# A change to a kernel

A Trainium2 kernel in raw Bass. Each change is traced through the code before it is run; then its result is given, and at the end why.

## The inputs

From the reference program:

~~~python
D_MODEL = 1024
BATCH = 1
SEQ = 1024
DEPTH = 1
N_MIXERS = 2
EPS = 1e-6
GDN_QK_HEADS = 8
GDN_V_HEADS = 16
GDN_HEAD_DIM = 128
GDN_CONV = 4
GDN_CHUNK = 64
GDN_QK_W = GDN_QK_HEADS * GDN_HEAD_DIM
GDN_V_W = GDN_V_HEADS * GDN_HEAD_DIM
GDN_CONV_W = 2 * GDN_QK_W + GDN_V_W
GDN_IN = GDN_CONV_W + GDN_V_W + 2 * GDN_V_HEADS
NSA_HEADS = 16
NSA_GROUPS = 4
NSA_HPG = NSA_HEADS // NSA_GROUPS
NSA_HEAD_DIM = 64
NSA_CMP_LEN = 32
NSA_CMP_STRIDE = 16
NSA_SLC_LEN = 64
NSA_TOP_K = 8
NSA_WINDOW = 512
NSA_QBLOCK = 128
NSA_Q_W = NSA_HEADS * NSA_HEAD_DIM
NSA_KV_W = NSA_GROUPS * NSA_HEAD_DIM
NSA_IN = 2 * NSA_Q_W + 6 * NSA_KV_W + 3 * NSA_HEADS
REL_BUCKETS = 32
REL_MAX_DIST = 128
NEG_INF = -1e30
N_HEADS_A = 4
HEAD_DIM_A = 64
W_A = N_HEADS_A * 2 * HEAD_DIM_A
N_HEADS_B = 4
HEAD_DIM_B = D_MODEL // 8
W_B = N_HEADS_B * HEAD_DIM_B
CONV_W = 4
Q_BLOCK = 128
MLSTM_CHUNK = 64
N_IN = 4 * W_A + 5 * W_B + 2 * N_HEADS_B + 2 * D_MODEL
_drawn_inputs = setup_inputs
def setup_inputs(seed=0):
    out = dict(first_inputs(seed))
    for name, value in second_inputs(seed + 1).items():
        if name != "x":
            out[name + "_2"] = value
    return out
def setup_inputs(seed=0):
    import zlib
    import numpy as np
    out = dict(_drawn_inputs(seed))
    spreads = {}
    factors = {'ada_b': 3.06}
    for name, (base, spread) in spreads.items():
        noise = np.random.default_rng([zlib.crc32(name.encode()), seed]).standard_normal(out[name].shape)
        drawn = base * np.exp(spread * noise) if base else spread * noise
        out[name] = jnp.asarray(drawn.astype(out[name].dtype))
    for name, factor in factors.items():
        out[name] = (out[name] * factor).astype(out[name].dtype)
    return out
~~~

## The kernel

This version passes the check below. Parts that the changes do not touch are left out, as marked.

~~~python
from contextlib import ExitStack
import numpy as np
import concourse.bass as bass
from concourse import mybir
F32 = mybir.dt.float32
F32R = mybir.dt.float32r
ALU = mybir.AluOpType
ACT = mybir.ActivationFunctionType
AX = mybir.AxisListType.X
P = 128
D = 1024
T = 1024
KD = D // P
# ... lines 14 to 16 left out
QK_HEADS = 8
V_HEADS = 16
DH = 128
BLK = 32
# ... lines 21 to 23 left out
HA, DA = 4, 64
HB = 4
TAPS = 4
# ... lines 27 to 30 left out
    shape = list(ap.shape)
    shape[axis] = n
    return ap.broadcast_to(shape)
def stage_norm(nc, ctx, io, keep):
    own = ExitStack()
    with own:
        def sb(name, shape, dt=F32):
            return own.enter_context(nc.sbuf_tensor(name, shape, dt))
        def ps(name):
            return own.enter_context(nc.psum_tensor(name, [P, HALF], F32))
        sem = nc.alloc_semaphore
        RING = 3
        x_sb = sb("x_sb", [P, KD, T])
# ... lines 44 to 59 stand in the diff
        x_in = [sem(f"a_x_in{i}") for i in range(KD)]
        ada_in = [sem(f"a_ada_in{i}") for i in range(RING)]
# ... lines 62 to 66 left out
        ss_done = sem("a_ss_done")
# ... lines 68 to 70 left out
        gacc_done = sem("a_gacc_done")
# ... lines 72 to 80 left out
        def sync(sp, first_weights, next_weights, constants):
            sp.dma_start(cond[:], io["c"].broadcast_to([P, D])).then_inc(cond_in, 16)
            for dst, src in ((keep["ones"], io["ones"]), (keep["ident"], io["ident"])):
                sp.dma_start(dst[:], src).then_inc(const_in, 16)
            for k in range(KD):
                sp.dma_start(x_sb[:, k, :], io["xT"][:, k, :]).then_inc(x_in[k], 16)
            for dst, src in ((ada_b, io["ada_b"]), (g_col, io["norm_g"])):
                sp.dma_start(dst[:], src).then_inc(small_in, 16)
            first_weights(0)
            for k in range(KD):
                if k >= RING:
                    sp.wait_ge(mod_done, 2 * (k - RING + 1))
                sp.dma_start(ada[:, k % RING, :, :], io["ada_w"][k]).then_inc(ada_in[k % RING], 16)
                if k == 1:
                    first_weights(1)
# ... lines 96 to 101 stand in the diff
        def scalar(act):
            act.wait_ge(cond_in, 16)
            nc.scalar.activation(cond[:], cond[:], ACT.Silu).then_inc(cond_done, 1)
            for k in range(KD):
                act.wait_ge(x_in[k], 16)
                if k >= 4:
                    act.wait_ge(ss_done, (k - 4) // 2 + 1)
                nc.scalar.activation(sq[:, k % 4, :], x_sb[:, k, :], ACT.Square).then_inc(sq_done, 1)
            nc.scalar.preload_act_table_set(EXP_LN)
            act.wait_ge(ss_done, KD // 2)
            act.wait_ge(eps_set, 1)
            for i in range(2):
                nc.scalar.activation(rinv[:, i * HALF:(i + 1) * HALF], ps_ss[i][:], ACT.Ln,
                                     scale=1.0 / D, bias=keep["eps"][:, 0:1]).then_inc(ln_done, 1)
            act.wait_ge(ln_done, 2)
            nc.scalar.activation(rinv[:], rinv[:], ACT.Exp, scale=-0.5).then_inc(rinv_done, 1)
            for k in range(KD):
# ... lines 119 to 122 left out
                nc.scalar.activation(h[:, k % 3, :], x_sb[:, k, :], ACT.Identity,
                                     scale=gain[:, k:k + 1], bias=mod[:, k:k + 1]).then_inc(h_done, 1)
                act.wait_ge(h_done, k + 1)
                nc.scalar.activation(h_hi[:, k, :], h[:, k % 3, :], ACT.Copy).then_inc(hi_done, 1)
        def tensor(pe, pieces):
            pe.wait_ge(const_in, 32)
            for j in range(KD // 2):
# ... lines 130 to 133 left out
                last.then_inc(ss_done, 1)
# ... lines 135 to 141 left out
        def vector(dve, split):
            def modulation(k):
                dve.wait_ge(ada_in[k % RING], 16 * (k // RING + 1))
                for q in range(2):
                    weigh(ada[:, k % RING, q, :], q * KD + k).then_inc(acc_done, 1)
            def modulate(k):
                dve.wait_ge(acc_done, 2 * k + 2)
                nc.vector.tensor_tensor(mod[:, k:k + 1], sums[:, k:k + 1], ada_b[:, k:k + 1], ALU.add).then_inc(mod_done, 1)
                nc.vector.tensor_scalar(gain[:, k:k + 1], sums[:, KD + k:KD + k + 1], scale_b[:, k:k + 1], g_col[:, k:k + 1],
                                        ALU.add, ALU.mult).then_inc(mod_done, 1)
            def normed(k):
                dve.wait_ge(rinv_done, 1)
                nc.vector.tensor_tensor(x_sb[:, k, :], x_sb[:, k, :], rinv[:], ALU.mult).then_inc(xn_done, 1)
# ... lines 155 to 173 left out
            for k in range(1, KD):
                modulation(k)
                normed(k)
                modulate(k)
# ... lines 178 to 188 stand in the diff
            "vector_gate": vector_gate, "gate_set": gate_made}
N_CONV = [4] * QK_HEADS + [0]
Z_SHARE = (0, 2, 2, 1, 2, 1, 2, 1, 5)
CARRIED = (3, 5, 7)
JOB_AT = [1 + sum(N_CONV[:i]) + sum(Z_SHARE[:i]) for i in range(QK_HEADS + 2)]
SLOTS = NT + 2
AHEAD = 10
def plan(i):
    halves = [(j, h) for j in range(N_CONV[i] + Z_SHARE[i]) for h in range(2)]
    if i in CARRIED:
# ... lines 199 to 202 left out
    out, behind = [], []
# ... lines 204 to 221 left out
    def send(n):
        nonlocal sent, behind
        for _ in range(min(n, len(slices) - sent)):
            s = slices[sent]
            if s[2:] == (0, 1):
                out.append(("split", s[1]))
            elif s[2:] == (0, 2):
                out.append(("weights", s[1]))
            out.append(s)
            sent += 1
            behind = [(n - 1, x) for n, x in behind]
            out.extend(x for n, x in sorted(behind, key=lambda e: e[0]) if n <= 0)
            behind = [(n, x) for n, x in behind if n > 0]
            if s[3] == KD - 1:
                finish(s)
    g = i - 1
# ... lines 238 to 258 stand in the diff
    ahead = i < QK_HEADS
    out.append(("lanes_in",))
    send(AHEAD - sent)
    for q in range(LANE_STEPS):
        out.append(("lane", q))
        send(5)
        if ahead and q == 2:
            out.append(("bcast", i))
    out.extend([("lanes_out",), ("diag_in",)])
    send(len(slices) - 16 - sent)
# ... lines 269 to 275 left out
    for c in range(NT):
        b, odd = c // 2, c % 2
        out.append(("read", c))
        if ahead and odd:
            out.append(("gram", i, b))
            if b:
                out.extend([("vmul", i, b - 1), ("kmul", i, b - 1)])
        elif ahead and c:
            out.extend([("vcols", i, b - 1), ("kcols", i, b - 1), ("grammul", i, b - 1)])
        out.append(("solve", c))
        if ahead and not odd:
            out.append(("dexp", i, b) if b else ("edge", i))
        out.append(("write", c))
        if ahead and odd and b < 3:
            out.append(("decay", i, b + 1))
    if ahead:
        out.extend([("grammul", i, 3), ("vcols", i, 3), ("kcols", i, 3), ("reset", i), ("vmul", i, 3), ("kmul", i, 3),
# ... lines 293 to 298 stand in the diff
        def sb(name, shape, dt=F32):
            return own.enter_context(nc.sbuf_tensor(name, shape, dt))
        def ps(name):
            return own.enter_context(nc.psum_tensor(name, [P, HALF], F32))
        sem = nc.alloc_semaphore
        h_hi, h_lo, ident, ones = keep["h_hi"], keep["h_lo"], keep["ident"], keep["ones"]
        w_raw, w_hi, w_lo, tri, conv_w, adt = (keep[n] for n in ("w_raw", "w_hi", "w_lo", "tri", "conv_w", "adt"))
        pre = sb("pre", [P, 2, TAPS - 1 + T])
# ... lines 307 to 310 left out
        gam = sb("gam", [P, SLOTS, 2, P])
# ... lines 312 to 314 left out
        U = sb("U", [P, NT, 2, P])
# ... lines 316 to 318 left out
        TD = sb("TD", [P, 2 * NT, 2 * BLK])
# ... lines 320 to 322 left out
        S = sb("S", [P, 2, P])
# ... lines 324 to 332 left out
        p_job = [ps("p_job0"), ps("p_job1")]
        p_mone, p_mtwo, p_turn, p_pre = ps("p_mone"), ps("p_mtwo"), ps("p_turn"), ps("p_pre")
# ... lines 335 to 339 left out
        N_IT = QK_HEADS + 1
        N_JOBS = JOB_AT[-1]
        plans = [plan(i) for i in range(N_IT)]
        cst = sem("b_cst")
        w_in = sem("b_w_in"); w_hi_done = sem("b_w_hi"); w_lo_done = sem("b_w_lo")
        half_done = sem("b_half"); evac_done = sem("b_evac"); conv_step = sem("b_conv")
# ... lines 346 to 348 left out
        g_act = sem("b_gact"); g_dve = sem("b_gdve"); g_pe = sem("b_gpe"); g_out = sem("b_gout")
# ... lines 350 to 353 left out
        v_ready = sem("b_vr"); vb_done = sem("b_vb"); k_ready = sem("b_kr"); kd_done = sem("b_kd")
        relayed = sem("b_relay"); al_in = sem("b_alin"); eye_in = sem("b_eyein"); lane_done = sem("b_lane")
        turned = sem("b_turned"); ul_out = sem("b_ulout"); diag_in = sem("b_diag"); u_zero = sem("b_uzero")
# ... lines 357 to 363 left out
        Uu = U[:].rearrange("p c a t -> p (c a) t")
        atu = at[:].rearrange("p c a t -> p (c a) t")
        TL = AL
        def job(i, j):
            return JOB_AT[i] + j
# ... lines 369 to 373 left out
            return gam[:, slot(i, 2 * b):slot(i, 2 * b) + 2]
# ... lines 375 to 385 stand in the diff
        def blk(n):
# ... lines 387 to 389 left out
        with nc.Block() as block:
            @block.sync
            def _(sp):
# ... lines 393 to 396 left out
                def constants():
                    for dst, src in ((tri[:], io["tri"]), (conv_w[:], io["conv_w"]),
                                     (adt[32:48, 0:2], io["adt"])):
                        sp.dma_start(dst, src).then_inc(cst, 16)
                norm["sync"](sp, load, lambda: load(2), constants)
                for i in range(N_IT):
                    g = i - 1
                    for s in plans[i]:
# ... lines 405 to 445 left out
                        elif s[0] == "diag_in":
                            if g >= 1:
                                sp.wait_ge(solve_ready, 2 * NT * g)
                            else:
                                sp.wait_ge(u_zero, 2)
# ... lines 451 to 458 left out
                        elif s[0] == "zstore":
                            J = job(i, s[1])
                            sp.wait_ge(evac_done, 2 * J + 2)
                            sp.dma_start(io["z_scr"][z_head(i, s[1])], pre[:, J % 2, TAPS - 1:]
# ... lines 463 to 469 left out
                    sp.wait_ge(z_stored[q], 16 * V_HEADS // 2)
# ... lines 471 to 482 stand in the diff
                            pool.wait_ge(diff_done, 4 * i + b + 1)
# ... lines 484 to 504 left out
            def _(act):
                def evac(J, h, func=ACT.Copy):
                    act.wait_ge(half_done, 2 * J + h + 1)
                    nc.scalar.activation(pre[:, J % 2, TAPS - 1 + h * HALF:TAPS - 1 + (h + 1) * HALF], job_bank(J, h)[:],
                                         func).then_inc(evac_done, 1)
# ... lines 510 to 516 stand in the diff
                act.wait_ge(pad_set, 8)
                evac(0, 0)
                evac(0, 1)
                act.wait_ge(evac_done, 2)
                nc.scalar.activation(gt0[0:48, :], pre[0:48, 0, TAPS - 1:], ACT.Identity, scale=adt[0:48, 2:3],
# ... lines 522 to 531 left out
                nc.scalar.activation(grow[0:16, :], gt0[0:16, :], ACT.Exp, scale=-1.0).then_inc(g_act, 1)
                for i in range(N_IT):
                    g = i - 1
                    for s in plans[i]:
                        if s[0] == "evac":
# ... lines 537 to 540 left out
                            if h == 0:
                                if J == 2:
                                    act.wait_ge(g_act, 2)
                                elif J > 2:
                                    it, jt = before(J - 2)
                                    if jt < N_CONV[it]:
                                        act.wait_ge(conv_step, 16 * it + 4 * (jt + 1))
                                    else:
                                        act.wait_ge(z_stored[z_head(it, jt) % 2], 16 * (z_head(it, jt) // 2 + 1))
                            evac(J, h, ACT.Copy if 0 <= j < N_CONV[i] else ACT.Silu)
                        elif s[0] == "gcols":
                            act.wait_ge(g_pe, 1)
                            nc.scalar.activation(cols[:].rearrange("p a b -> p (a b)"), p_turn[:], ACT.Copy
# ... lines 554 to 560 stand in the diff
                                act.wait_ge(gram_ready, 4 * i)
# ... lines 562 to 568 left out
                        elif s[0] == "silu":
                            j = s[1]
                            act.wait_ge(conv_step, 16 * i + 4 * (j + 1))
                            nc.scalar.activation(conv_dst(i, j), conv_dst(i, j), ACT.Silu).then_inc(silu_done, 1)
                        elif s[0] == "nsquare":
                            w, h = s[1:]
                            m = 4 * i + 2 * w + h
                            src = (qv[:, 0, :] if w == 0 else kT[:, i % 2, :])[:, h * HALF:(h + 1) * HALF]
# ... lines 577 to 584 stand in the diff
                        elif s[0] == "norm":
                            w, h = s[1:]
# ... lines 587 to 594 left out
                            nc.scalar.activation(nrm[m % 2], nrm[m % 2], ACT.Exp, scale=-0.5,
# ... lines 596 to 617 left out
                        elif s[0] == "merge":
# ... lines 619 to 624 left out
                            elif q == 1:
                                nc.scalar.activation(TD[32:64, :, 0:BLK], grid(p_turn, 32, 64, BLK, 0, 16),
                                                     ACT.Copy, scale=-1.0).then_inc(merge_act, 1)
                                nc.scalar.activation(Uu[0:32, :, 32:64], grid(p_turn, 0, 32, BLK, 0, 16),
                                                     ACT.Copy, scale=-1.0).then_inc(merge_act, 1)
# ... lines 630 to 632 left out
                            else:
                                nc.scalar.activation(Uu[0:64, 0:8, 64:128], grid(p_turn, 0, 64, 2 * BLK, 0, 8),
                                                     ACT.Copy, scale=-1.0).then_inc(merge_act, 1)
# ... lines 636 to 651 left out
            def _(pe):
                def piece(J, h, k):
                    if h == 0 and k == 0:
                        pe.wait_ge(w_lo_done, J + 1)
                    if k == 0 and J >= 2:
# ... lines 657 to 664 stand in the diff
                    last = nc.tensor.matmul(bank, lo, h_hi[:, k, cut], start=False, stop=(k == KD - 1))
                    if k == KD - 1:
# ... lines 667 to 671 left out
                norm["tensor"](pe, first_pieces)
                for i in range(N_IT):
                    g = i - 1
                    for s in plans[i]:
                        if s[0] == "slice":
                            if job(i, s[1]) > 1:
                                piece(job(i, s[1]), s[2], s[3])
                        elif s[0] == "gcols":
# ... lines 680 to 682 left out
                                last = nc.tensor.transpose(p_turn[:, 64 * t:64 * (t + 1)],
                                                           grow[0:64, t * P:(t + 1) * P], ident[0:64, 0:64])
# ... lines 685 to 691 stand in the diff
                            if i >= 1:
                                pe.wait_ge(gram_used, 8 * i)
# ... lines 694 to 721 left out
                        elif s[0] == "kcols":
                            p, b = s[1:]
                            pe.wait_ge(nmul, 4 * (p + 1))
                            if b >= 1:
                                pe.wait_ge(kd_done, 4 * p + b)
                            elif p >= 1:
                                pe.wait_ge(evac_done, 2 * JOB_AT[p + 1] - (p + 1 in CARRIED))
# ... lines 729 to 783 left out
                        elif s[0] == "write":
# ... lines 785 to 787 left out
                            pe.wait_ge(kd_done, 4 * (g + 1))
# ... lines 789 to 799 left out
            def _(dve):
# ... lines 801 to 808 left out
                norm["vector"](dve, split)
                for q in range(2):
                    nc.vector.memset(pre[:, q, 0:TAPS - 1], 0.0).then_inc(pad_set, 1)
# ... lines 812 to 817 left out
                split(2)
# ... lines 819 to 825 stand in the diff
                nc.vector.scalar_tensor_tensor(gt1[0:48, :], gt0[0:48, :], -1.0, gt0[0:48, :],
                                               ALU.mult, ALU.min).then_inc(g_dve, 1)
                for q in range(1, TAPS):
                    tap(0, 0, q)
# ... lines 830 to 841 left out
                for i in range(N_IT):
                    g = i - 1
                    for s in plans[i]:
# ... lines 845 to 855 stand in the diff
                            m = 4 * i + 2 * w + h
# ... lines 857 to 872 left out
                        elif s[0] == "edge":
                            p = s[1]
                            dve.wait_ge(rows_in, 64 * (p + 1))
                            if p >= 1:
                                dve.wait_ge(kd_done, 4 * p)
# ... lines 878 to 983 left out
def stage_out(nc, io, keep, own):
    if True:
        def sb(name, shape, dt=F32):
            return own.enter_context(nc.sbuf_tensor(name, shape, dt))
        sem = nc.alloc_semaphore
# ... lines 989 to 992 left out
        x1 = sb("x1", [P, KD, T])
# ... lines 994 to 999 left out
        sq = sb("sq3", [P, 2, T])
        sq_hi, sq_lo = (part[:, V_HEADS - KD - 4:V_HEADS - KD - 2, :] for part in (y2_hi, y2_lo))
        ones_r = sb("ones_r", [P, P], F32R)
        rinv = sb("rinv3", [P, T])
# ... lines 1004 to 1020 left out
        cst = sem("c_cst"); x_in = sem("c_x"); o_in = [sem(f"c_o{q}") for q in range(3)]; z_in = [sem(f"c_z{q}") for q in range(3)]
        sq_done = sem("c_sq"); sqhi_done = sem("c_sqhi"); sqlo_done = sem("c_sqlo"); ones_set = sem("c_ones"); ss_done = sem("c_ss"); ln_done = sem("c_ln"); rinv_done = sem("c_rinv")
# ... lines 1023 to 1029 left out
        def sync(sp, next_load):
# ... lines 1031 to 1044 left out
            for dst, src in ((nw, io["norm_w"]), (fg, io["final_g"]), (np_col, io["norm_pre"])):
                sp.dma_start(dst[:], src).then_inc(cst, 16)
            for m in range(len(steps)):
                if m < V_HEADS:
                    if m >= 3:
                        sp.wait_ge(ylo_done, m - 2)
# ... lines 1051 to 1059 stand in the diff
                if k == first_ch[2]:
                    next_load(1)
                sp.wait_ge(bank_used, 2 * (k + 1))
                sp.dma_start(io["x1_scr"][k], x1[:, k, :]).then_inc(x1_out, 16)
# ... lines 1064 to 1067 left out
        def scalar(act):
            def squares(k):
                act.wait_ge(both_set, 5)
                act.wait_ge(bank_used, 2 * (k + 1))
                for r in range(2):
                    if 2 <= k < KD - 1:
                        act.wait_ge(added, 2 * (k - 2) + r + 1)
                    elif k < 2:
                        act.wait_ge(ylo_done, V_HEADS)
                        act.wait_ge(ss_done, V_HEADS)
                    dst = total[:, r, :] if k == 0 else zb[:, r, :] if k == KD - 1 else sq[:, r, :]
                    nc.scalar.activation(dst, x1[:, k, :], ACT.Square,
                                         scale=(1.0 if r else both[:, k:k + 1])).then_inc(sq2, 1)
            nc.scalar.preload_act_table_set(EXP_LN)
            def square(n):
                act.wait_ge(o_in[n % 3], 16 * (n // 3 + 1))
                if n >= 2:
                    act.wait_ge(ss_done, n - 1)
                nc.scalar.activation(sq[:, n % 2, :], ob[:, n % 3, :], ACT.Square).then_inc(sq_done, 1)
                act.wait_ge(sq_done, n + 1)
                nc.scalar.activation(sq_hi[:, n % 2, :], sq[:, n % 2, :], ACT.Copy).then_inc(sqhi_done, 1)
# ... lines 1089 to 1093 left out
            nc.scalar.activation(both[:], both[:], ACT.Exp, scale=0.5).then_inc(both_set, 1)
            for n in range(V_HEADS):
                act.wait_ge(ss_done, n + 1)
                if n >= 1:
                    act.wait_ge(y_done, n)
                for i in range(2):
                    nc.scalar.activation(rinv[:, i * HALF:(i + 1) * HALF], p_ss[i][:], ACT.Ln,
                                         scale=1.0 / DH, bias=eps[:, 0:1]).then_inc(ln_done, 1)
                act.wait_ge(ln_done, 2 * n + 2)
                nc.scalar.activation(rinv[:], rinv[:], ACT.Exp, scale=-0.5).then_inc(rinv_done, 1)
# ... lines 1104 to 1133 left out
        def tensor(pe, next_pieces):
            def sums(n):
                pe.wait_ge(sqlo_done, n + 1)
                if n >= 1:
                    pe.wait_ge(ln_done, 2 * n)
                for i in range(2):
                    cut = slice(i * HALF, (i + 1) * HALF)
                    nc.tensor.matmul(p_ss[i][:], ones_r[:], sq_hi[:, n % 2, cut], start=True, stop=False)
                    last = nc.tensor.matmul(p_ss[i][:], ones_r[:], sq_lo[:, n % 2, cut], start=False, stop=True)
                last.then_inc(ss_done, 1)
# ... lines 1144 to 1146 left out
            def final_sums(r, part):
# ... lines 1148 to 1153 left out
                else:
                    pe.wait_ge(sq2, 2 * (KD - 3 + part) + r + 1)
# ... lines 1156 to 1185 left out
            for k in range(KD):
                if k == 4:
                    pe.wait_ge(ri2, 2)
                    for t in range(NT):
                        last = nc.tensor.transpose(p_ss[t // 4][:, (t % 4) * P:(t % 4 + 1) * P],
                                                   rinv[:, t * P:(t + 1) * P], ident[:])
                    last.then_inc(rt_ready, 1)
                pe.wait_ge(hlo, k + 1)
                next_pieces(k)
# ... lines 1195 to 1201 stand in the diff
                        cut = slice(i * HALF, (i + 1) * HALF)
                        nc.vector.scalar_tensor_tensor(x1[:, ch, cut], p_out[2 * c + i][:],
                                                       keep["gate"][:, ch:ch + 1], x1[:, ch, cut],
# ... lines 1205 to 1232 left out
            def low_square(n):
                dve.wait_ge(sqhi_done, n + 1)
                if n >= 2:
                    dve.wait_ge(ss_done, n - 1)
                nc.vector.tensor_tensor(sq_lo[:, n % 2, :], sq[:, n % 2, :], sq_hi[:, n % 2, :].bitcast(F32),
                                        ALU.subtract).then_inc(sqlo_done, 1)
            dve.wait_ge(cst, 48)
# ... lines 1240 to 1287 left out
MIX_GATES = ("za", "ob", "zb")
GATE_SHARE = (0, 2, 2, 2, 6)
def mix_jobs():
    gates = [(name, head) for head in range(HB) for name in MIX_GATES]
# ... lines 1292 to 1294 left out
        out.append(([(name, i) for name in MIX_INPUTS] if i < HB else []) + gates[at:at + n])
# ... lines 1296 to 1300 left out
def mix_plan(i):
    recurs = i > 0
    slices = [("slice", MIX_AT[job], h, k) for job in MIX_JOBS[i] for h in range(2) for k in range(KD)]
    steps, behind = [], []
# ... lines 1305 to 1331 left out
    def send(upto):
        nonlocal sent, behind
        while sent < min(upto, len(slices)):
            s = slices[sent]
            if s[2:] == (0, 2):
                out.append(("weights", s[1]))
            out.append(s)
            sent += 1
            behind = [(n - 1, x) for n, x in behind]
            out.extend(x for n, x in behind if n <= 0)
            behind = [(n, x) for n, x in behind if n > 0]
            if s[3] == KD - 1:
                out.append(("evac", s[1], s[2]))
                if s[2] == 1:
                    name = MIX_LIST[s[1]][0]
                    if name in ("qb", "kb"):
                        j = ("qb", "kb").index(name)
                        behind += [(1 + 2 * q, ("tap", j, q)) for q in range(TAPS)] + [(10, ("silu", j))]
                    if name in MIX_GATES:
                        out.append(("gstore", s[1]))
# ... lines 1352 to 1361 left out
def stage_mix(nc, io, keep, own):
    if True:
        def sb(name, shape, dt=F32):
            return own.enter_context(nc.sbuf_tensor(name, shape, dt))
        def ps(name, n=HALF):
            return own.enter_context(nc.psum_tensor(name, [P, n], F32))
        sem = nc.alloc_semaphore
# ... lines 1369 to 1371 left out
        pre = sb("m_pre", [P, TAPS - 1 + T])
        conv_w = sb("m_conv_w", [P, HB, 2, TAPS])
# ... lines 1374 to 1409 left out
        p_job = [ps("m_job0"), ps("m_job1")]
# ... lines 1411 to 1417 left out
        N_IT = HB + 1
# ... lines 1419 to 1423 left out
        cst = sem("d_cst"); lq_in = sem("d_lq")
# ... lines 1425 to 1439 left out
        def job(i, j):
            return MIX_AT[(MIX_INPUTS[j], i)]
# ... lines 1442 to 1521 left out
        def scalar(act):
            def evac(J, h, out, func=ACT.Copy, scale=1.0):
                act.wait_ge(half_done, 2 * J + h + 1)
                nc.scalar.activation(out[:, h * HALF:(h + 1) * HALF], job_bank(J, h), func,
                                     scale=scale).then_inc(evac_done, 1)
# ... lines 1527 to 1535 left out
            for i in range(N_IT):
                g = i - 1
                o, n = order[i]
                for s in plans[i]:
# ... lines 1540 to 1573 left out
                    elif s[0] == "silu":
                        dst = (qb, kb)[s[1]][:, i % 2, :]
# ... lines 1576 to 1604 left out
                    elif s[0] == "blend":
# ... lines 1606 to 1609 left out
                        nc.scalar.activation(sc[:, t % 2, 1, 0:w], sc[:, t % 2, 1, 0:w], ACT.Copy,
                                             scale=r1[:, t % 2:t % 2 + 1]).then_inc(p1_done, 1)
                    elif s[0] == "cols":
# ... lines 1613 to 1627 left out
                        else:
                            act.wait_ge(edge_act, 2 * g + 1)
                            for t in range(4):
                                last = nc.scalar.activation(kw[:, 4 * h + t, :], bank[:, t * P:(t + 1) * P], ACT.Copy,
                                                            scale=wk[:, 4 * h + t:4 * h + t + 1])
# ... lines 1633 to 1753 left out
        def vector(dve):
# ... lines 1755 to 1797 left out
            for i in range(N_IT):
                g = i - 1
                o, n = order[i]
                for s in plans[i]:
                    if s[0] == "weights" and 3 < s[1] + 1:
                        split(dve, s[1] + 1)
                    elif s[0] == "tap":
                        j, q = s[1:]
                        base = 8 * i + 4 * j
                        dst = (qb, kb)[j][:, i % 2, :]
# ... lines 1808 to 1911 left out
MERGE_JOBS = ([("ga", c) for c in range(KD)] + [("gb", 0)]
              + [job for c in range(1, KD) for job in (("gb", c), ("ab", c - 1))] + [("ab", KD - 1)])
def stage_merge(nc, io, keep, own, mix):
    if True:
        def sb(name, shape, dt=F32):
            return own.enter_context(nc.sbuf_tensor(name, shape, dt))
        def ps(name):
            return own.enter_context(nc.psum_tensor(name, [P, HALF], F32))
        sem = nc.alloc_semaphore
        h_hi, h_lo, ident, ones, eps = (keep[n] for n in ("h_hi", "h_lo", "ident", "ones", "eps"))
        NY = HA + HB
        e_raw = sb("e_raw", [P, KD * P])
        y_hi = sb("y_hi", [P, NY, T], F32R)
        y_lo = sb("y_lo", [P, NY, T], F32R)
# ... lines 1926 to 1930 left out
        sq = sb("e_sq", [P, T])
        rinv = sb("e_rinv", [P, T])
        ny = sb("ny", [P, NY])
        sgb = g1
# ... lines 1935 to 1941 stand in the diff
        sg_done = sem("e_sg"); m1 = sem("e_m1"); m2 = sem("e_m2"); m3 = sem("e_m3")
        wo_in = [sem(f"e_wo{k}") for k in range(KD)]; wo_hi = sem("e_wohi"); wo_lo = sem("e_wol"); half_free = sem("e_hf")
        mg_hi = sem("e_mh"); mg_lo = sem("e_ml"); np_in = sem("e_np")
        x_in = [sem("e_x0"), sem("e_x1")]; o_ready = sem("e_or"); x_ready = sem("e_xr")
# ... lines 1946 to 1948 left out
        at = {job: J for J, job in enumerate(MERGE_JOBS)}
        LAST_GATE = at[("gb", KD - 1)]
        wo_raw = [w_raw[0], w_raw[1], ab[:, 0, :], ab[:, 1, :], sq[:], rinv[:],
# ... lines 1952 to 1954 left out
        tmp, fin = [sq, rinv], [w_raw[0], w_raw[1]]
        def load(sp, J):
            if J >= 3:
                sp.wait_ge(w_lo_done, J - 2)
            elif J == 2:
# ... lines 1960 to 1976 stand in the diff
            sp.wait_ge(yl, NY)
# ... lines 1978 to 1989 left out
            for t in range(NT):
# ... lines 1991 to 1994 left out
                sp.dma_start(xt[t % 2], io["x1_scr"][:, :, t * P:(t + 1) * P].rearrange("k p t -> p k t")
                             ).then_inc(x_in[t % 2], 16)
# ... lines 1997 to 2003 left out
        def scalar(act):
            def square(n):
                if n < HA:
                    act.wait_ge(in_a[n % 2], 16 * (n // 2 + 1))
                else:
                    act.wait_ge(ob_done, n - HA + 1)
                if n >= 1:
                    act.wait_ge(ss_done, n)
                nc.scalar.activation(sq[:], ab[:, n % 2, :], ACT.Square).then_inc(sq_done, 1)
# ... lines 2013 to 2021 left out
            def wo_part(k):
                act.wait_ge(wo_in[k], 16)
                nc.scalar.activation(y_hi[:, k, :], wo_raw[k], ACT.Copy).then_inc(wo_hi, 1)
# ... lines 2025 to 2058 left out
            for t in range(NT):
# ... lines 2060 to 2069 left out
                nc.scalar.activation(rr[:, 0:1], rr[:, 0:1], ACT.Ln, scale=1.0 / D, bias=eps[:, 0:1]).then_inc(r_ln, 1)
                act.wait_ge(r_ln, 2 * t + 1)
                nc.scalar.activation(rr[:, 0:1], rr[:, 0:1], ACT.Exp, scale=-0.5).then_inc(r_ln, 1)
        def tensor(pe):
            def sums(n):
                pe.wait_ge(sq_done, n + 1)
                if n >= 1:
                    pe.wait_ge(ln_done, 2 * n)
                for i in range(2):
                    last = nc.tensor.matmul(p_ss[i][:], ones[:], sq[:, i * HALF:(i + 1) * HALF],
                                            start=True, stop=True)
                last.then_inc(ss_done, 1)
# ... lines 2082 to 2086 left out
            for J, (what, c) in enumerate(MERGE_JOBS):
# ... lines 2088 to 2092 left out
                if what == "ab":
                    if c == 0:
                        pe.wait_ge(yl, NY)
                        pe.wait_ge(ln_done, 2 * NY)
                    else:
                        pe.wait_ge(m2, c)
                    for q in range(2):
                        for i in range(2):
                            cut = slice(i * HALF, (i + 1) * HALF)
                            for k in range(HA):
                                n = HA * q + k
                                last = three(banks[4 + 2 * q + i][:], J, n, y_hi[:, n, cut], y_lo[:, n, cut],
                                             k == 0, k == HA - 1)
                        if q == 0 and J == NJ - 1:
                            last.then_inc(half_free, 1)
                else:
                    G = c + KD * (what == "gb")
                    if G >= 2:
                        pe.wait_ge(sg_done, 2 * (G - 1))
                    for i in range(2):
                        cut = slice(i * HALF, (i + 1) * HALF)
# ... lines 2114 to 2121 stand in the diff
                if t >= 2:
                    pe.wait_ge(fx, t - 1)
# ... lines 2124 to 2151 left out
        def vector(dve):
# ... lines 2153 to 2165 left out
                                        ALU.subtract).then_inc(mg_lo, 1)
            def wo_low(k):
# ... lines 2168 to 2175 stand in the diff
            split(1)
            dve.wait_ge(cst, 16)
# ... lines 2178 to 2187 stand in the diff
                nc.vector.scalar_tensor_tensor(g1[:], b, ny[:, n:n + 1], y_lo[:, n, :].bitcast(F32),
                                               ALU.mult, ALU.mult).then_inc(gz, 1)
                dve.wait_ge(gz, n + 1)
                dve.wait_ge(ri_done, n + 1)
                nc.vector.tensor_tensor(b, g1[:], rinv[:], ALU.mult).then_inc(yb, 1)
                dve.wait_ge(yb, n + 1)
                nc.vector.tensor_copy(y_hi[:, n, :], b).then_inc(yh, 1)
                open_out(n + 1)
                dve.wait_ge(yh, n + 1)
                nc.vector.tensor_tensor(y_lo[:, n, :], b, y_hi[:, n, :].bitcast(F32), ALU.subtract).then_inc(yl, 1)
                if n:
                    split(n + 2)
            for J in range(KD, NJ):
                if J + 2 < NJ:
                    split(J + 2)
                what, c = MERGE_JOBS[J]
# ... lines 2204 to 2252 left out
def stage_after(nc, ctx, io, keep):
    first, second, third = ExitStack(), ExitStack(), ExitStack()
    with ExitStack() as front:
        for name, shape, dt in (("m_raw", [P, KD * P], F32), ("m_hi", [P, 2, KD * P], F32R),
                                ("m_lo", [P, 2, KD * P], F32R)):
            keep[name] = front.enter_context(nc.sbuf_tensor(name, shape, dt))
# ... lines 2259 to 2321 left out
def _layout(inputs):
# ... lines 2323 to 2341 left out
    ga = _tiles(win2, [[(0, gate0 + c * P, P)] for c in range(KD)])
# ... lines 2343 to 2373 left out
def build(nc, io):
    with ExitStack() as ctx:
        def sb(name, shape, dt=F32):
            return ctx.enter_context(nc.sbuf_tensor(name, shape, dt))
# ... lines 2378 to 2385 left out
        with nc.cleanup_on_exit(), ExitStack() as front:
            for name, shape, dt in (("w_raw", [P, KD * P], F32), ("w_hi", [P, 2, KD * P], F32R),
                                    ("w_lo", [P, 2, KD * P], F32R), ("tri", [P, P], F32),
                                    ("conv_w", [P, QK_HEADS, 4, TAPS], F32), ("adt", [P, 3], F32)):
                keep[name] = front.enter_context(nc.sbuf_tensor(name, shape, dt))
# ... lines 2391 to 2409 left out
    io = {}
    for name, a in arrays.items():
        io[name] = nc.dram_tensor("in_" + name, a.shape, F32, kind="ExternalInput").ap()
    for name, shape in SCRATCH.items():
        io[name] = nc.dram_tensor(name, shape, F32, kind="Internal").ap()
# ... lines 2415 to 2418 left out
~~~

## The check

Each version is built for the chip and then run in the instruction-level simulator with its race detector on. The run must end, and the outputs must be finite and agree with the reference within bounds. A version can fail by a data race, a semaphore race, a deadlock, NaN or inf, wrong values, a read of memory that it has not written, or a refusal by the build. The simulator fills memory that was never written with NaN and refuses most reads of bytes that still belong to an earlier tile. The race detector takes semaphore waits and drains, with what follows from them, as order. Queue order serves between TensorE's matmuls and transposes, except in the row-tile case below; on another engine it does not order a compute instruction's write after an earlier compute instruction's read, whatever the distance. It also counts as data races, when nothing orders them, two engines on one PSUM bank and 32-partition quadrant, reads included; two matmuls from different row tiles of one tiling mode into one bank and quadrant; and two Pool instructions in which different Q7 cores both read or both write the same 16 partitions, the cores being counted from each operand's start partition. A wait on an engine's compute instruction covers its earlier compute instructions. Most reads of SBUF or PSUM bytes last written under another tensor's name are refused, padding included.

## Change 1, to the kernel above

~~~diff
--- before.py
+++ after.py
@@ -44,16 +44,16 @@
         h = sb("h", [P, 3, T])
         sq = sb("sq", [P, 4, T])
         ada = sb("ada", [P, RING, 2, D])
-        rinv = sb("rinv", [P, T])
-        ada_g = sb("ada_g", [P, KD - 2, D])
         cond = sb("cond", [P, D])
+        ada_g = sb("ada_g", [P, KD - 4, D])
         ada_b = sb("ada_b", [P, 3 * KD])
         scale_b = sb("scale_b", [P, KD])
         g_col = sb("g_col", [P, KD])
         sums = sb("sums", [P, 3 * KD])
         mod = sb("mod", [P, KD])
         gain = sb("gain", [P, KD])
-        gates = [ada_g[:, k, :] for k in range(KD - 2)] + [ada[:, 0, q, :] for q in range(2)]
+        rinv = sb("rinv", [P, T])
+        gates = [ada_g[:, k, :] for k in range(KD - 4)] + [sq[:, 1 + q, :] for q in range(2)] + [ada[:, 0, q, :] for q in range(2)]
         ps_ss = [ps("ps_ss0"), ps("ps_ss1")]
         h_hi, h_lo = keep["h_hi"], keep["h_lo"]
         small_in = sem("a_small_in")
@@ -96,6 +96,8 @@
             constants()
             next_weights()
             for k in range(KD):
+                if k == KD - 4:
+                    sp.wait_ge(ss_done, KD // 2)
                 if k == KD - 2:
                     sp.wait_ge(mod_done, 2 * (KD - 1))
                 sp.dma_start(gates[k], io["ada_g"][k]).then_inc(gate_in[k], 16)
@@ -178,11 +180,13 @@
                 if k >= 2:
                     low(k - 1)
             low(KD - 1)
-        def vector_gate(dve):
-            for k in range(KD):
+        def vector_gate(dve, part):
+            for k in range((1 - part) * KD // 2, (2 - part) * KD // 2):
                 dve.wait_ge(gate_in[k], 16)
                 weigh(gates[k], 2 * KD + k).then_inc(gacc_done, 1)
-            dve.wait_ge(gacc_done, KD)
+            dve.wait_ge(gacc_done, (part + 1) * KD // 2)
+            if part == 0:
+                return
             nc.vector.tensor_tensor(keep["gate"][:], sums[:, 2 * KD:3 * KD], ada_b[:, 2 * KD:3 * KD], ALU.add
                                     ).then_inc(gate_made, 1)
     return {"sync": sync, "scalar": scalar, "tensor": tensor, "vector": vector,
@@ -238,21 +242,27 @@
     if i == 0:
         send(2 * 2 * KD)
         out.extend([("gcols",), ("bcast", 0)])
-        send(14)
+        send(5)
+        out.append(("gates", 0))
+        send(9)
         out.append(("edge", 0))
         for b in range(4):
             for what in ("decay", "dexp"):
                 out.append((what, 0, b))
                 send(2)
+        out.append(("gates", 1))
         send(len(slices))
-        return out + [x for n, x in sorted(behind, key=lambda e: e[0])]
+        return out + [x for n, x in sorted(behind, key=lambda e: e[0]) if x[:2] not in (("tap", 3), ("silu", 3))]
     if i == 1:
         out.append(("reset", 0))
         send(2)
         out.append(("queries", 0))
         for b in range(4):
             out.extend([("gram", 0, b), ("grammul", 0, b)])
-            send(2)
+            if b < 3:
+                send(2)
+        out.extend([("tap", -1, q) for q in range(TAPS)] + [("silu", -1)])
+        send(5)
         for b in range(4):
             out.extend([("vcols", 0, b), ("kcols", 0, b), ("vmul", 0, b), ("kmul", 0, b)])
             send(1)
@@ -293,6 +303,8 @@
                     ("queries", i)])
     send(len(slices))
     return out + [x for n, x in sorted(behind, key=lambda e: e[0])]
+def late(i, j):
+    return (i - 1, N_CONV[i - 1] + Z_SHARE[i - 1] + j) if j < 0 else (i, j)
 def stage_deltanet(nc, ctx, io, keep, norm):
     own = ExitStack()
     with own:
@@ -375,11 +387,11 @@
         def job_bank(J, h):
             return (p_mone, p_mtwo)[h] if J == 1 else p_job[h]
         def k_bank(p):
-            return p_job[1] if p else p_mone
+            return p_job[p + 1 not in CARRIED] if p else p_mone
         def z_head(i, j):
             return job(i, j) - 1 - sum(N_CONV[:i + (j >= 0)])
-        def first_right(J):
-            return [i for i in range(2, N_IT) if J == JOB_AT[i] - (i in CARRIED)]
+        def behind_columns(J, h):
+            return [i for i in range(2, N_IT) if (J, h) == (JOB_AT[i], i not in CARRIED)]
         def before(J):
             i = max(i for i in range(N_IT) if JOB_AT[i] <= J)
             return i, J - JOB_AT[i]
@@ -471,12 +483,13 @@
                 sp.wait_ge(o_stored[0], 16 * QK_HEADS * NT // 2)
             @block.gpsimd
             def _(pool):
-                pool.wait_ge(norm["gate_set"], 1)
-                nc.gpsimd.memset(U[:], 0.0).then_inc(u_zero, 1)
-                nc.gpsimd.memset(TD[:], 0.0).then_inc(u_zero, 1)
                 pool.wait_ge(cst, 48)
                 for i in range(N_IT):
                     g = i - 1
+                    if i == 1:
+                        pool.wait_ge(norm["gate_set"], 1)
+                        nc.gpsimd.memset(U[:], 0.0).then_inc(u_zero, 1)
+                        nc.gpsimd.memset(TD[:], 0.0).then_inc(u_zero, 1)
                     for s in plans[i]:
                         if s[0] == "decay":
                             b = s[2]
@@ -510,7 +523,8 @@
                 norm["scalar"](act)
                 def first_tap(i, j):
                     nc.scalar.activation(conv_dst(i, j), pre[:, job(i, j) % 2, 0:T], ACT.Copy,
-                                         scale=conv_w[:, i, j, 0:1]).then_inc(conv_step, 1)
+                                         scale=conv_w[:, late(i, j)[0], late(i, j)[1], 0:1]
+                                         ).then_inc(conv_step, 1)
                 act.wait_ge(cst, 48)
                 nc.scalar.preload_act_table_set(EXP_LN)
                 nc.scalar.activation(adt[32:48, 0:1], adt[32:48, 0:1], ACT.Exp).then_inc(g_act, 1)
@@ -554,7 +568,7 @@
                                                  ).then_inc(g_act, 1)
                             act.wait_ge(g_act, 6)
                             nc.scalar.activation(eg[:], cols[:, :, 32:48], ACT.Exp).then_inc(g_act, 1)
-                        elif s[0] == "tap" and s[2] == 0 and i + s[1]:
+                        elif s[0] == "tap" and s[2] == 0 and (i, s[1]) != (0, 0):
                             j = s[1]
                             act.wait_ge(evac_done, 2 * job(i, j) + 2)
                             if i >= 1 and j == 0:
@@ -577,8 +591,6 @@
                             act.wait_ge(silu_done, 4 * i + w + 1)
                             if m >= 1:
                                 act.wait_ge(nss_done, m)
-                            else:
-                                act.wait_ge(norm["gate_set"], 1)
                             if i >= 2 and w == 0 and h == 0:
                                 act.wait_ge(merge_ready, 4 * g)
                             nc.scalar.activation(nsq, src, ACT.Square).then_inc(nsq_done, 1)
@@ -657,8 +669,8 @@
                         pe.wait_ge(evac_done, 2 * (J - 1) + h + 1 if J > 2 else h + 1)
                     cut = slice(h * HALF, (h + 1) * HALF)
                     hi, lo = w_hi[:, J % 2, k * P:(k + 1) * P], w_lo[:, J % 2, k * P:(k + 1) * P]
-                    if h == 1 and k == 0 and first_right(J):
-                        pe.wait_ge(kd_done, 4 * first_right(J)[0])
+                    if k == 0 and behind_columns(J, h):
+                        pe.wait_ge(kd_done, 4 * behind_columns(J, h)[0])
                     bank = job_bank(J, h)[:]
                     nc.tensor.matmul(bank, hi, h_hi[:, k, cut], start=(k == 0), stop=False)
                     nc.tensor.matmul(bank, hi, h_lo[:, k, cut], start=False, stop=False)
@@ -685,7 +697,6 @@
                             last.then_inc(g_pe, 1)
                         elif s[0] == "nsum":
                             m = 4 * i + 2 * s[1] + s[2]
-                            pe.wait_ge(norm["gate_set"], 1)
                             pe.wait_ge(nsq_done, m + 1)
                             if m >= 1:
                                 pe.wait_ge(nln, m)
@@ -819,7 +830,8 @@
                 def tap(i, j, q):
                     dst = conv_dst(i, j)
                     dve.wait_ge(conv_step, 16 * i + 4 * j + q)
-                    nc.vector.scalar_tensor_tensor(dst, pre[:, job(i, j) % 2, q:q + T], conv_w[:, i, j, q:q + 1], dst,
+                    w = conv_w[:, late(i, j)[0], late(i, j)[1], q:q + 1]
+                    nc.vector.scalar_tensor_tensor(dst, pre[:, job(i, j) % 2, q:q + T], w, dst,
                                                    ALU.mult, ALU.add).then_inc(conv_step, 1)
                 dve.wait_ge(cst, 48)
                 dve.wait_ge(g_act, 2)
@@ -845,11 +857,12 @@
                         if s[0] == "split" and 2 < job(i, s[1]) + 1 < N_JOBS:
                             split(job(i, s[1]) + 1)
                         elif s[0] == "gcols":
-                            norm["vector_gate"](dve)
                             dve.wait_ge(g_act, 7)
                             nc.vector.scalar_tensor_tensor(nbe[:], cols[:, :, 0:16], -1.0, eg[:],
                                                            ALU.mult, ALU.mult).then_inc(g_dve, 1)
-                        elif s[0] == "tap" and s[2] and i + s[1]:
+                        elif s[0] == "gates":
+                            norm["vector_gate"](dve, s[1])
+                        elif s[0] == "tap" and s[2] and (i, s[1]) != (0, 0):
                             tap(i, *s[1:])
                         elif s[0] == "norm":
                             w, h = s[1:]
@@ -1051,9 +1064,9 @@
                     sp.dma_start(zb[:, m % 3, :], io["z_scr"][m]).then_inc(z_in[m % 3], 16)
                 if 2 <= m + 1 < V_HEADS:
                     load_o(m + 1)
-                if m == 6:
-                    sp.dma_start(x1[:], io["xT"]).then_inc(x_in, 16)
                 load_w(m)
+                if 3 <= m < 3 + KD:
+                    sp.dma_start(x1[:, m - 3, :], io["xT"][:, m - 3, :]).then_inc(x_in, 16)
             sp.wait_ge(wlo_done, len(steps))
             next_load(0)
             for k in range(KD):
@@ -1195,7 +1208,7 @@
         def vector(dve, next_split):
             def drain(q):
                 dve.wait_ge(w_used, V_HEADS * (q + 1))
-                dve.wait_ge(x_in, 16)
+                dve.wait_ge(x_in, 16 * KD)
                 for c in range(CH_PASS[q]):
                     ch = first_ch[q] + c
                     for i in range(2):
@@ -1935,7 +1948,7 @@
         rr = sb("e_rr", [P, 2])
         banks = [ps(f"e_b{i}") for i in range(8)]
         p_ss = banks[6:8]
-        cst = sem("e_cst"); nys = sem("e_nys"); in_a = [sem("e_ina0"), sem("e_ina1")]; in_g = sem("e_ing")
+        cst = sem("e_cst"); nys = sem("e_nys"); in_a = [sem("e_ina0"), sem("e_ina1")]; in_g = [sem("e_ing0"), sem("e_ing1"), sem("e_ing2")]
         ob_done = sem("e_ob"); sq_done = sem("e_sq"); ss_done = sem("e_ss"); ln_done = sem("e_ln"); ri_done = sem("e_ri")
         gz = sem("e_gz"); yb = sem("e_y"); yh = sem("e_yh"); yl = sem("e_yl")
         w_in = [sem("e_w0"), sem("e_w1")]; w_hi_done = sem("e_whi"); w_lo_done = sem("e_wlo"); job_done = sem("e_job")
@@ -1960,17 +1973,18 @@
                 sp.wait_ge(mix["low_made"], mix["jobs"] + 1)
             sp.dma_start(w_raw[J % 2], io["w3"][J]).then_inc(w_in[J % 2], 16)
         def sync(sp):
+            def load_gate(m):
+                row = 3 * m if m < HA else 3 * (m - HA) + 2
+                sp.dma_start(y_lo[:, m, :].bitcast(F32), io["g_scr"][row]).then_inc(in_g[m % 3], 16)
+                if m >= HA:
+                    sp.dma_start(y_hi[:, m, :].bitcast(F32), io["g_scr"][3 * (m - HA) + 1]).then_inc(in_g[m % 3], 16)
             sp.dma_start(ny[:], io["norm_y"]).then_inc(cst, 16)
             for n in range(NY):
                 if n >= 2:
                     sp.wait_ge(yl, n - 1)
                 sp.dma_start(ab[:, n % 2, :], io["a_scr"][n]).then_inc(in_a[n % 2], 16)
-                if n == 1:
-                    for m in range(NY):
-                        row = 3 * m if m < HA else 3 * (m - HA) + 2
-                        sp.dma_start(y_lo[:, m, :].bitcast(F32), io["g_scr"][row]).then_inc(in_g, 16)
-                    for m in range(HA, NY):
-                        sp.dma_start(y_hi[:, m, :].bitcast(F32), io["g_scr"][3 * (m - HA) + 1]).then_inc(in_g, 16)
+                for m in range(n + 1 if n else 0, min(n + 2, NY)):
+                    load_gate(m)
                 load(sp, n + 2)
             for J in range(NY + 2, NJ):
                 load(sp, J)
@@ -2114,8 +2128,9 @@
                         for k in range(KD):
                             last = three(banks[2 * (G % 2) + i][:], J, k, h_hi[:, k, cut], h_lo[:, k, cut],
                                          k == 0, k == KD - 1)
-                        if what == "ga" and i == (c == 0):
-                            sums(c)
+                        if what == "ga" and c:
+                            if c == 1 or i == 0:
+                                sums(c - (c == 1 and i == 0))
                 last.then_inc(job_done, 1)
             def residual(t):
                 pe.wait_ge(x_in[t % 2], 16 * (t // 2 + 1))
@@ -2168,8 +2183,12 @@
                 dve.wait_ge(wo_hi, k + 1)
                 nc.vector.tensor_tensor(y_lo[:, k, :], wo_raw[k], y_hi[:, k, :].bitcast(F32),
                                         ALU.subtract).then_inc(wo_lo, 1)
+            def gates_in(n):
+                past = [m for m in range(n + 1) if m % 3 == n % 3]
+                dve.wait_ge(in_g[n % 3], 16 * sum(1 + (m >= HA) for m in past))
             def open_out(n):
                 if HA <= n < NY:
+                    gates_in(n)
                     dve.wait_ge(in_a[n % 2], 16 * (n // 2 + 1))
                     nc.vector.tensor_tensor(ab[:, n % 2, :], ab[:, n % 2, :], y_hi[:, n, :].bitcast(F32), ALU.mult
                                             ).then_inc(ob_done, 1)
@@ -2178,10 +2197,10 @@
             nc.vector.tensor_scalar(ny[:, 0:HA], ny[:, 0:HA], 0.8, None, ALU.mult).then_inc(nys, 1)
             dve.wait_ge(nys, 1)
             split(2)
-            dve.wait_ge(in_g, 16 * (NY + HB))
             for n in range(NY):
                 b = ab[:, n % 2, :]
                 if n < HA:
+                    gates_in(n)
                     dve.wait_ge(in_a[n % 2], 16 * (n // 2 + 1))
                 else:
                     dve.wait_ge(ob_done, n - HA + 1)
~~~

### Trace

1. The diff, hunk by hunk.
- `stage_norm` buffers: `ada_g` falls from 6 to 4 rows, `cond` moves ahead of it, and `rinv` moves to the end. Gates 4 and 5 land in `sq[:, 1]` and `sq[:, 2]`, gates 6 and 7 in `ada[:, 0, q]`.
- `sync`: a wait on `ss_done` is added before gate 4. `vector_gate` is split in two parts.
- `plan`: ("gates", 0) and ("gates", 1) are added. Tap 3 and silu 3 of iteration 0 move into plan 1 as j = -1. `late` is added.
- `k_bank` and `behind_columns`: the PSUM bank of the k columns when the next iteration is carried.
- Pool: the memsets of `U` and `TD` move to i == 1.
- The `gate_set` waits at `nsquare` and `nsum` go.
- `stage_out`: `x1` is loaded in 8 pieces.
- `stage_merge`: `in_g` becomes three semaphores, gate loads are spread out, and `sums` moves.

2. Norm addresses. `x_sb` is 0–32 KiB, `h` 32–44, `sq` 44–60, `ada` 60–84, `cond` 84–88, `ada_g` 88–104, then the small tensors, then `rinv`. The top shrinks by 8 KiB, so space is no question.

3. Can the DMA into `sq[:, 1]` meet a late reader? Slot k % 4 is reused in ACT under `act.wait_ge(ss_done, (k - 4) // 2 + 1)`, so `ss_done` is what frees a slot. There are KD // 2 = 4 increments, and `sp.wait_ge(ss_done, KD // 2)` waits for all of them. The ACT writes precede those sums. Gates 6 and 7 wait `mod_done` 14. That is k = 6, the last user of ring slot 0 (k = 0, 3, 6), so it holds.

4. Gate counts. Part 0 covers range(4, 8) and waits `gacc_done` 4. Part 1 covers range(0, 4) and waits 8. Each gate has its own `gate_in[k]`. Part 1 then forms `keep["gate"]` after all reads are complete, so `gate_set` still means every gate buffer is free.

5. Do stage-two tensors overwrite gate data before it is read? The norm stack and the deltanet stack share addresses. Part 0 comes before `edge` and `decay` on DVE and waits for its own accumulations. If the diffs behind `pool.wait_ge(diff_done, ...)` come from the later DVE steps, Pool's `gam` writes follow part 0. `U` and `TD` are written only after `gate_set`. The DVE work of i = 1 follows part 1 with its waits. The placement of `nsq`, `nbe`, the rows and the early DMA targets is in left-out lines; that cannot be closed. The move of `rinv` above `ada_g` fits `nsq` lying at the top, where only the dead `rinv` now lives.

6. The `U` memset: who needs it? `diag_in` on sync waits `u_zero` 2 when g < 1. Pool reaches the memsets after its iteration-0 decays, and `gate_set` comes from DVE in plan 0. Sync's gate DMAs are all issued before its plans. There is no cycle.

7. Late taps. Iteration 0 has jobs 1..4. j = 3 ends on the last slice, so its taps are queued with no slice after them. All of them are in the leftover list and the filter drops all of them. Nothing is emitted twice.

8. In plan 1, job(1, -1) = 5 - 1 = 4, so the slot is `pre[:, 0]`, the job's own. `late(1, -1)` = (0, 4 + 0 - 1) = (0, 3), the right weights. `tap` waits 16 - 4 + q = 12 + q, as tap (0, 3) would. The silu waits 16 + 4·0 = 16. The guard `(i, s[1]) != (0, 0)` lets (1, -1) through, where `i + s[1]` would have dropped it. `conv_dst` is left out; whether -1 names the j = 3 destination is not shown. A tuple of destinations would give it.

9. Deadlock over `conv_step`? evac(5, 0) calls before(3) = (0, 2) and needs 12, which is reached in plan 0. evac(6, 0) calls before(4) = (0, 3) and needs 16. The taps come after 2 + 6 = 8 slices of plan 1, and job 6 starts past slice 16. ACT meets the late tap and silu first. The silu's wait for 16 also keeps tap (1, 0) from incrementing early. `silu_done` becomes 4 before the q silu makes 5, so `nsquare` keeps its count.

10. Banks for the k columns. i = 3 is carried, so for p = 2 the bank is `p_job[0]`. `kcols` waits `2 * JOB_AT[3] - 1`, which covers (JOB_AT - 1, h = 0), the last user of bank 0. The carried half uses bank 1. The next use of bank 0 is (JOB_AT[3], 0), where `behind_columns` waits `kd_done` 12 = 4·3. For i = 2, not carried, the bank is `p_job[1]`, the wait is 2 * JOB_AT, and the guard is on (JOB_AT[2], 1) with `kd_done` 8. Both close, and i = 8 follows the uncarried case.

11. Does the carried half collide now that it no longer waits? It writes bank 1, while the column evacuation reads bank 0. The Trainium skill's PSUM page makes bank × quadrant the unit of collision, so different banks are clean. Its own reuse is guarded by `evac_done` 2(J - 1) + 2.

12. `x1` in `stage_out`: m = 3..10 gives pieces 0..7, and `x_in` reaches 128. `drain` waits `16 * KD` = 128, the full total, so shared in-flight DMAs cannot meet it early. The pieces go to distinct columns.

13. `in_g`: sync n = 0 loads m = 0, 1; n = 1 loads 2; n = 6 loads 7; n = 7 none. `gates_in(0)` is 16. `gates_in(4)` covers m = 1, 4: 1 + 2 = 3, so 48. `gates_in(7)` covers 1, 4, 7, so 80. The DMA guide warns that two DMAs in flight on one semaphore can satisfy a partial wait. DMA m + 3 is issued at n = m + 2 after yl ≥ m + 1, hence after DVE passed `gates_in(m)`. The warning is met.

14. Order on DVE at n = 3: `open_out(4)` needs gate 4, issued at sync n = 3 after yl ≥ 2, and ab(4), issued after yl ≥ 3. DVE has finished n = 0..2, which gives yl = 3, so it proceeds. `y_hi[:, 4]` is overwritten only after `ob_done`.

15. `sums`: c = 1 gives sums(0) at i = 0 and sums(1) at i = 1; c = 2..7 give one each. All eight occur once, in order. `split(2)` needs only the end of job 0. `job_done` for job 1 sits on a matmul issued before sums(1), so a wait inside sums(1) does not hold it. sums(1) needs `ss_done` 1 through ACT, supplied half a job earlier. Banks 6 and 7 are apart from 0..3. ACT's middle lines are left out.

16. Weighing. Counters, banks and aliases agree wherever printed. The riskiest access is the gate data in `sq[:, 1:3]`, kept alive into the deltanet stage. Its arrival is closed by `sp.wait_ge(ss_done, KD // 2)` and its release by `dve.wait_ge(gacc_done, (part + 1) * KD // 2)`. An unseen address overlap would be a data race, and is the main remaining doubt, with `conv_dst(1, -1)` after it. The forecast is a pass.

Verdict before the run: it passes the check (chance of passing: 73 in 100).

### Result

The version passed the check.

## Why change 1 passed

A near version failed with a data race:

~~~text
RaceCondition: Single-core race (core 0)
WRITE(gam) without proper synchronization with prior op WRITE(sq) which is DVE instruction #109, but this WRITE is only synchronized with DVE instructions through #105.
Prior Instruction I-8117 : DVE TENSOR_TENSOR_REDUCE wait:S[a_gate_in5]>=16 out=[dt.float32@sq_set+2048:[[4096, 128], [1, 1024]], dt.float32@sums_set+21:[[24, 128], [1, 1]]] in=[dt.float32@sq_set+2048:[[4096, 128], [1, 1024]], dt.float32@cond_set:[[1024, 128], [1, 1024]], 0, 1] isa_opcode=174 verify=True op_name=TENSOR_TENSOR_REDUCE rd1_en=True subdim=0 shape=CustomDveShape.TTSS imm2=0.0 row=1 perf_max=0 stateful=False 
[cut]
~~~

From that version to this one:

~~~diff
--- before.py
+++ after.py
@@ -185,7 +185,7 @@
                 dve.wait_ge(gate_in[k], 16)
                 weigh(gates[k], 2 * KD + k).then_inc(gacc_done, 1)
+            dve.wait_ge(gacc_done, (part + 1) * KD // 2)
             if part == 0:
                 return
-            dve.wait_ge(gacc_done, KD)
             nc.vector.tensor_tensor(keep["gate"][:], sums[:, 2 * KD:3 * KD], ada_b[:, 2 * KD:3 * KD], ALU.add
                                     ).then_inc(gate_made, 1)
~~~

`plan(0)` puts ("gates", 0) before `edge`, `decay` and `dexp`, while gate rows 4 and 5 now lie in `sq[:, 1]` and `sq[:, 2]`. By the message, `gam` takes over bytes of the closed norm stage's `sq`. Part 0 reads those rows and also writes each in place.

The line that keeps this right is `dve.wait_ge(gacc_done, (part + 1) * KD // 2)`, standing before `if part == 0: return`. Part 0 does 4 weighings and waits for 4, so every later DVE step, and whatever waits on one, comes after those weighings. `gate_set` cannot serve here, since it follows part 1, after the decays.

The near version returned from part 0 before any wait on `gacc_done`; its only waits there were those on `gate_in[k]`, for the DMAs. Its message names DVE #109, which waits on `a_gate_in5` and writes `sq_set+2048`, that is `sq[:, 2]`, gate 5. The `WRITE(gam)` was synchronized with DVE only through #105. The writer's engine is not printed. By the check, a wait on a DVE instruction after #109 would have covered #109, so a Pool step behind a later DVE increment does not fit the message; a write by a later DVE step itself, with no wait in between, would fit. The rule comes from the message and the check: DVE queue order alone completes nothing, only a wait or a drain does.

The trace in hindsight. The forecast was right. Step 4 counted the two waits as 4 and 8, and step 5 tied part 0's wait to the `gam` writes; together they reach the cause. Step 5 rested on a conditional about `diff_done` and left the placement of `nsq` and the early DMA targets open. Step 8 guessed `conv_dst(1, -1)`. Step 15 took ACT's middle lines and the need of `split(2)` on trust. The pass settles these doubts for the simulator: no overlap raced and the late taps reached a right destination. The near run confirms that `gam` overlies `sq`. A run on the chip: not run.

To carry over. When a block that reads aliased scratch is split and a part moves ahead of the next stage's first writes, check that a wait that covers this part's completions, or an explicit drain, stands between it and those writes; a wait in the other part, behind those writes, comes too late.
